# A change to a kernel

A Trainium2 kernel in raw Bass. Each change is traced through the code before it is run; then its result is given, and at the end why.

## The inputs

From the reference program:

~~~python
D_MODEL = 1024
BATCH = 1
SEQ = 256
DEPTH = 1
HEAD_DIM = 64
FOX_HEADS = 8
DIFF_HEADS = 4
FOX_WIDTH = FOX_HEADS * HEAD_DIM
DIFF_WIDTH = DIFF_HEADS * 2 * HEAD_DIM
MIX_WIDTH = FOX_WIDTH + DIFF_WIDTH
IN_WIDTH = 3 * FOX_WIDTH + FOX_HEADS + 3 * DIFF_WIDTH
D_FF = ((8 * D_MODEL // 3 + 255) // 256) * 256
BLOCK_Q = 128
EPS = 1e-6
PLE_DIM = 256
SGU_CHUNK = 128
SGU_GROUPS = 8
SGU_WIDTH = D_MODEL
SGU_GROUP_DIM = SGU_WIDTH // SGU_GROUPS
ATT_HEADS = 16
ATT_WIDTH = ATT_HEADS * HEAD_DIM
MOBA_BLOCK = 256
MOBA_TOPK = 3
Q_CHUNK = 64
REL_BUCKETS = 32
REL_MAX_DIST = 1024
D_FF_2 = 4 * D_MODEL
SPLITS = (SGU_WIDTH, SGU_WIDTH, ATT_WIDTH, ATT_WIDTH, ATT_WIDTH, D_MODEL, D_MODEL)
IN_COLS = sum(SPLITS)
_gather_blocks = jax.vmap(jax.vmap(lambda blocks, idx: blocks[idx]))
_drawn_inputs = setup_inputs
def setup_inputs(seed=0):
    out = dict(first_inputs(seed))
    for name, value in second_inputs(seed + 1).items():
        if name != "x":
            out[name + "_2"] = value
    return out
def setup_inputs(seed=0):
    import zlib
    import numpy as np
    out = dict(_drawn_inputs(seed))
    spreads = {}
    factors = {'ln1_g': 8.0,
     'ln2_g': 8.0,
     'b_f': 8.0,
     'fox_qk_g': 8.0,
     'diff_qk_g': 8.0,
     'diff_lam': 3.128,
     'diff_norm_g': 25.732,
     'ln_v_g_2': 41.912,
     'ln_v_b_2': 64.0,
     'norm_ple_g_2': 200.0,
     'norm_mix_g_2': 8.0,
     'b_sgu_spatial_2': 8.0,
     'rel_bias_2': 27.093,
     'norm_ffn_g_2': 8.0,
     'p_2': 8.0,
     'w_ple_gate_2': 8.0,
     'w_ple_proj_2': 8.0}
    for name, (base, spread) in spreads.items():
        noise = np.random.default_rng([zlib.crc32(name.encode()), seed]).standard_normal(out[name].shape)
        drawn = base * np.exp(spread * noise) if base else spread * noise
        out[name] = __import__('jax').numpy.asarray(drawn.astype(out[name].dtype))
    for name, factor in factors.items():
        out[name] = (out[name] * factor).astype(out[name].dtype)
    return out
~~~

## The kernel

This version passes the check below. Parts that the changes do not touch are left out, as marked.

~~~python
from contextlib import ExitStack
from math import exp as _exp
import numpy as np
import concourse.bass as bass
from concourse import mybir
F32 = mybir.dt.float32
F32R = mybir.dt.float32r
ALU = mybir.AluOpType
ACT = mybir.ActivationFunctionType
AX = mybir.AxisListType.X
P = 128
D = 1024
S = 256
TB = S // P
KC = D // P
HD = 64
FOX, DIFF, MOBA = 8, 4, 16
W = 512
DFF = 2816
DFF2 = 4096
EPS = 1e-6
MASKED = -1e30
BUCKETS = 32
LAM_INIT = 0.8 - 0.6 * _exp(0.0)
SKEW = 384
RAW, SPL = 4, 3
C_ID, C_MASK, C_ALIBI, C_HOT = 0, 128, 384, 1408
C_ALL = C_HOT + SKEW
V_C, V_LN1, V_LN2, V_MIX, V_FFN, V_PLE, V_BS, V_QK, V_DN = 0, 8, 16, 24, 32, 40, 48, 56, 60
V_ALL = 61
PAIRS = FOX // 2 + DIFF + MOBA // 2
FOX_P, DIFF_P = FOX // 2, DIFF
BETWEEN = {"fox": (3, 1, 2, 1, 1), 2: (3, 2, 1, 0, 2), 3: (3, 0, 2, 1, 1),
           "diff": (0, 1, 1, 2, 2), 7: (1, 1, 1, 0, 2), "moba": (2, 0, 1, 0, 1)}
def kind_of(u):
    return "fox" if u < FOX_P else "diff" if u < FOX_P + DIFF_P else "moba"
def plan():
    tiles, slabs, order = [], [], []
    def tile(name, n, chunks, operand, width=W):
        tiles.append(dict(name=name, n=n, K=chunks, operand=operand, width=width))
        return len(tiles) - 1
    def slab(T, weight, col, k0, chunks=4, width=W):
        s = len(slabs)
        slabs.append(dict(weight=weight, row=k0 * P, chunks=chunks, col=col, cols=width))
        return [("piece", dict(T=T, k=k0 + j, slab=s, off=j * width, first=j == 0, last=j == chunks - 1))
                for j in range(chunks)]
    def whole(name, n, weight, col, operand, width=W):
        T = tile(name, n, KC, operand, width)
        return slab(T, weight, col, 0, 4, width) + slab(T, weight, col, 4, 4, width) + [("evac", T)]
    def long(name, n, weight, operand, chunks):
        T = tile(name, n, chunks, operand)
        out = []
        for k0 in range(0, chunks, 4):
            out += slab(T, weight, n * W, k0, min(4, chunks - k0))
        return out + [("evac", T)]
    def halves(name, weight, col, operand, ahead, between, after=()):
        Ts = [tile(name, n, KC, operand) for n in range(2)]
        out = slab(Ts[0], weight, col, 0) + ahead + slab(Ts[1], weight, col + W, 0) + between
        for n, T in enumerate(Ts):
            out += slab(T, weight, col + n * W, 4) + [("evac", T)] + (after[n] if after else [])
        return out
    def insert(items, *at):
        out = list(items)
        for pos, steps in sorted(at, reverse=True, key=lambda x: x[0]):
            out[pos:pos] = steps
        return out
    def attention(us, filler, late=()):
        filler = list(filler)
        def fill(n):
            out = []
            while n > 0 and filler:
                it = filler.pop(0)
                out.append(it)
                n -= it[0] in ("piece", "ada")
            while filler and filler[0][0] not in ("piece", "ada"):
                out.append(filler.pop(0))
            return out
# ... lines 78 to 96 left out
    def turns(kind, n, pairs):
        return [("turn", (kind, n, h)) for h in pairs]
    def parts(kind, n, pairs):
        return [("part", (kind, n, h)) for h in pairs]
    ada = [("ada", j) for j in range(3 * KC)]
    order += [("cond", 0), ("sums", (0, 0)), ("sums", (0, 1)), ("norm", 0)]
    order += ada[:4] + [("mod", 0), *turns("norm", 0, (0, 1)), ("split", None), *parts("norm", 0, (0, 1))]
    fox = [tile("fox", n, KC, "h") for n in range(2)]
    order += insert(slab(fox[0], "w_in", 0, 0), *[(1 + j, [ada[4 + j]]) for j in range(4)])
    order += insert(slab(fox[1], "w_in", W, 0), (1, [("mod", 1), *turns("norm", 0, (2, 3))]))
    order += parts("norm", 0, (2, 3)) + [("vectors", 0), ("setup", 0), ("relbias", 0)]
    order += slab(fox[0], "w_in", 0, 4) + [("evac", fox[0])]
# ... lines 109 to 188 left out
TILES, SLABS, ORDER, TURNS = plan()
assert [p["slab"] for kind, p in ORDER if kind == "piece" and p["first"]] == list(range(len(SLABS)))
LAST_SLAB = {p["T"]: p["slab"] for kind, p in ORDER if kind == "piece"}
STREAM = [it for it in ORDER if it[0] in ("split", "ada")]
STREAM_AT = {it: n for n, it in enumerate(STREAM)}
def transfers(it):
    return 2 if it[0] == "ada" and it[1] < KC else 1
def spread(ap, n):
    return bass.AP(tensor=ap.tensor, offset=ap.offset, ap=[list(d) for d in ap.ap] + [[0, n]])
def backwards(ap):
    d = [list(x) for x in ap.ap]
    step, n = d[-1]
    return bass.AP(tensor=ap.tensor, offset=ap.offset + step * (n - 1), ap=d[:-1] + [[-step, n]])
def twice(ap):
    d = [list(d) for d in ap.ap]
    return bass.AP(tensor=ap.tensor, offset=ap.offset, ap=[d[0], [0, TB], d[1]])
def slabs_before(step, operand):
    n = 0
    for it in ORDER:
        if it == step:
            return n
        if it[0] == "piece" and it[1]["last"] and TILES[it[1]["T"]]["operand"] == operand:
            n = it[1]["slab"] + 1
    raise ValueError(step)
def turned_head(u, i):
    k = kind_of(u)
    if k == "fox":
        return 2 * u + i
    if k == "diff":
        return FOX + u - FOX_P
    return FOX + DIFF + 2 * (u - FOX_P - DIFF_P) + i
def pair_of_turned(j):
    if j < FOX:
        return j // 2
    if j < FOX + DIFF:
        return FOX_P + j - FOX
    return FOX_P + DIFF_P + (j - FOX - DIFF) // 2
def build(nc, A, out):
    ctx = ExitStack()
    with ctx:
        def sem(name):
            return ctx.enter_context(nc.semaphore(name))
        def sb(name, shape, dt=F32, where=None):
            return (where or ctx).enter_context(nc.sbuf_tensor(name, shape, dt))
        PS = ctx.enter_context(nc.psum_tensor("PS", [P, 8, W], F32))
        skew = nc.dram_tensor("skew_dram", [MOBA, SKEW], F32, kind="Internal")
        raw = sb("raw", [P, RAW, 4 * W])
        whi = sb("whi", [P, SPL, 4 * W], F32R)
        wlo = sb("wlo", [P, SPL, 4 * W], F32R)
        hT = sb("hT", [P, 2, KC, S], F32R)
        qT = sb("qT", [P, 2, 2, 2, S], F32R)
        gk = ExitStack()
        kT = sb("kT", [P, 2, 2, S], F32R, gk)
        gk.close()
        pin = sb("pin", [P, TB, W])[:, :, 0:2 * P]
        x = sb("x", [P, TB, D])
        con = sb("con", [P, C_ALIBI])
        identr = sb("identr", [P, P], F32R)
        col = sb("col", [P, V_ALL + 3])
        cond32 = sb("cond32", [P, KC, 32])
        lam = sb("lam", [P, 6])
        expo = sb("expo", [P, 16])
        mod = sb("mod", [P, 3, W])
        nmax = sb("nmax", [P, 2 * PAIRS, TB])
        lsum = sb("lsum", [P, 2 * PAIRS, TB])
        rinv = sb("rinv", [P, 2 * PAIRS, TB])
        nss = sb("nss", [P, 6, TB, 2])
        nrs = sb("nrs", [P, 6, TB])
        nrs2 = sb("nrs2", [P, 6, TB])
        ident = con[:, C_ID:C_ID + P]
        mask = con[:, C_MASK:C_MASK + 2 * P]
        g = ExitStack()
        tok1 = sb("tok1", [P, 6, TB, W], F32, g)
        sq = sb("sq", [P, TB, W], F32, g)
        mixT = sb("mixT", [P, 2, KC, S], F32R, g)
        alibi = sb("alibi", [P, DIFF, 2 * P], F32, g)
        AB = sb("AB", [P, 4, KC], F32, g)
        wfg = sb("wfg", [P, KC, FOX], F32, g)
        wfgs = sb("wfgs", [P, 2, KC, FOX], F32R, g)
        bf = sb("bf", [FOX, 1], F32, g)
        fgt = sb("fgt", [FOX, 4, S], F32, g)
        ones = sb("ones", [FOX, S], F32, g)
        cumq = sb("cumq", [P, TB, FOX], F32, g)
        ncum = sb("ncum", [P, 2, S], F32R, g)
        hss = sb("hss", [P, 4, TB * 8], F32, g)
        hrs = sb("hrs", [P, 4, TB * 8], F32, g)
        dss = sb("dss", [P, TB * DIFF], F32, g)
        drs = sb("drs", [P, TB * DIFF], F32, g)
        g1row = tok1[:, 0].rearrange("p t w -> p (t w)")
        gg = ExitStack()
        vec = sb("vec", [V_ALL, P], F32, gg)
        lamb = sb("lamb", [P, 4, HD], F32, gg)
        lprod = sb("lprod", [P, 2, HD], F32, gg)
        cond = sb("cond", [P, 2, KC], F32, gg)
        hot = sb("hot", [BUCKETS + 1, SKEW], F32, gg)
        table = sb("table", [BUCKETS + 1, MOBA], F32, gg)
        relrow = sb("relrow", [MOBA, SKEW], F32, gg)
        gg.close()
        gg = ExitStack()
        _ = sb("setup_space", [P, 2048], F32, gg)
        xn1 = sb("xn1", [P, TB, D], F32, gg)
        aff1 = sb("aff1", [P, 4, S], F32, gg)
        gg.close()
        gg = ExitStack()
        _2 = sb("cond_space", [P, 2048], F32, gg)
        sc1 = sb("sc1", [P, 2, 2, 3 * P], F32, gg)
        pt1 = sb("pt1", [P, 2, 3 * P], F32, gg)
        od = sb("od", [P, TB, W], F32, gg)
        mcum = sb("mcum", [P, 2, 3 * P], F32, gg)
        gg.close()
        g.close()
        g = ExitStack()
        hidT1 = sb("hidT1", [P, 2, DFF // P, S], F32R, g)
        hid1 = sb("hid1", [P, 2, TB, W], F32, g)
        th1 = sb("th1", [P, TB, W], F32, g)
        xnb = sb("xnb", [P, TB, D], F32, g)
        affb = sb("affb", [P, 4, S], F32, g)
        g2row = sb("g2row", [P, D], F32, g)
        tmpb = affb[:, :, :].rearrange("p c s -> p (c s)").rearrange("p (t w) -> p t w", t=TB)
        g.close()
        g = ExitStack()
        tok2 = sb("tok2", [P, 3, TB, D], F32, g)
        ub = sb("ub", [P, TB, D], F32, g)
        vb = sb("vb", [P, TB, D], F32, g)
        toep = sb("toep", [P, MOBA, 2 * P], F32, g)
        sc2 = sb("sc2", [P, 2, 2, 3 * P], F32, g)
        pt2 = sb("pt2", [P, 2, 3 * P], F32, g)
        wsT = sb("wsT", [P, 8, P], F32, g)
        ws = sb("ws", [P, 8, P], F32, g)
        th2 = ws[:, :, :].rearrange("p g s -> p (g s)").rearrange("p (t w) -> p t w", t=TB)
        ybT = sb("ybT", [P, S], F32, g)
        bn = sb("bn", [P, TB, 2, 6], F32, g)
        mv = sb("mv", [P, TB, 2], F32, g)
        vrs = sb("vrs", [P, TB], F32, g)
        lngb = toep[:, 0:8, :].rearrange("p h k -> p (h k)").rearrange("p (a d) -> p a d", a=2)
        g.close()
        g = ExitStack()
        hid2 = sb("hid2", [P, 2, TB, W], F32, g)
        xnc = sb("xnc", [P, TB, D], F32, g)
        gg = ExitStack()
        hidT2 = sb("hidT2", [P, 2, DFF2 // P, S], F32R, gg)
        gg.close()
        pp = sb("pp", [P, TB, D], F32, g)
        gfin = sb("gfin", [P, D], F32, g)
        fin = sb("fin", [P, TB, D], F32, g)
        thp = sb("thp", [P, 2, TB, W], F32, g)
        pT = qT[:, 0]
        g.close()
        raw_in = [sem(f"raw_in{i}") for i in range(RAW)]
        hi_made, lo_made = sem("hi_made"), sem("lo_made")
        ada_used = sem("ada_used")
        gemm_done = sem("gemm_done")
        cond_in, vec_in, x_in, setup_in = sem("cond_in"), sem("vec_in"), sem("x_in"), sem("setup_in")
        bias_in, gate_w_in, alibi_in = sem("bias_in"), sem("gate_w_in"), sem("alibi_in")
        c_ps, c_col, vec_ps, col_made, cond_th, cond_made = sem("c_ps"), sem("c_col"), sem("vec_ps"), sem("col_made"), sem("cond_th"), sem("cond_made")
        zeroed, expo_made, ident_made = sem("zeroed"), sem("expo_made"), sem("ident_made")
        rel_ps, rel_row, rel_out, rel_in = sem("rel_ps"), sem("rel_row"), sem("rel_out"), sem("rel_in")
        table_set, lam_dot, lam_exp, lam_made = sem("table_set"), sem("lam_dot"), sem("lam_exp"), sem("lam_made")
        mod_in, mod_T, ab_made = sem("mod_in"), sem("mod_T"), sem("ab_made")
        g_ps, g1_row, g2_row = sem("g_ps"), sem("g1_row"), sem("g2_row")
        sums_made, norm_rs = sem("sums_made"), sem("norm_rs")
        xn_act, xn_dve = sem("xn_act"), sem("xn_dve")
        turned, turn_aff, turn_hi, turn_lo = sem("turned"), sem("turn_aff"), sem("turn_hi"), sem("turn_lo")
# ... lines 352 to 357 left out
        mcum_in, score_ps, smax, exp_done = sem("mcum_in"), sem("score_ps"), sem("smax"), sem("exp_done")
# ... lines 359 to 361 left out
        drs_made, od_made = sem("drs_made"), sem("od_made")
        ybT_in, back_ps, yb_in = sem("ybT_in"), sem("back_ps"), sem("yb_in")
        scaled, x_done, hid_in, hid2_in = sem("scaled"), sem("x_done"), sem("hid_in"), sem("hid2_in")
        relu_in, gate_th, ga_th, ple_th = sem("relu_in"), sem("gate_th"), sem("ga_th"), sem("ple_th")
# ... lines 366 to 374 left out
        def slab_view(t, slot, s):
            m = SLABS[s]
            return t[:, slot, 0:m["chunks"] * m["cols"]]
        def landed(eng, it):
            n = STREAM_AT[it]
            eng.wait_ge(raw_in[n % RAW], 16 * sum(transfers(STREAM[m]) for m in range(n % RAW, n + 1, RAW)))
            return n % RAW
        def bank0(T):
            return 2 * (T % 2)
        def tile_ps(T):
            return PS[:, bank0(T):bank0(T) + TB, 0:TILES[T]["width"]]
        def complete(eng, T):
            eng.wait_ge(gemm_done, LAST_SLAB[T] + 1)
# ... lines 388 to 401 left out
        def turn_bank(q):
            return 4 + (q % 4 if q >= 4 else q % 2)
        def turn_of(key):
            kind, n, h = key
            c = slice(h * 2 * P, (h + 1) * 2 * P)
            if kind == "norm":
                if n >= 2:
                    return x[:, :, c], ((x_done, 2 * (2 * n - 1 + h // 2)),), hT, 2 * h
                return (xn1, xnb)[n][:, :, c], ((xn_act, n + 1), (xn_dve, n + 1)), hT, 2 * h
            if kind == "diff":
                return od[:, :, c], ((od_made, 1),), mixT, 4 + 2 * h
            if kind == "merge":
                return tok2[:, 0, :, n * W + h * 2 * P:n * W + (h + 1) * 2 * P], ((merged, n + 1),), hT, 4 * n + 2 * h
# ... lines 415 to 417 left out
        def is_affine(key):
            return key[0] == "norm" and key[1] < 2
        def affine(key):
            h = 2 * (key[2] % 2)
            return (aff1, affb)[key[1]][:, h:h + 2, :]
        def gain_of(key, c):
            kind, n, h = key
            if kind == "norm" and n >= 2:
                v = (V_MIX, V_FFN, V_PLE)[n - 2] + 2 * h + c
                return col[:, v:v + 1]
            if kind == "diff":
                return col[:, V_ALL + 2:V_ALL + 3]
            return 0.5 if kind == "merge" else None
        def heads_of(u):
            k = kind_of(u)
            if k == "moba":
                c = (u - FOX_P - DIFF_P) * P
                return tok2[:, 0, :, c:c + P], tok2[:, 1, :, c:c + P], 0.125, 1.0, (tok2_in, 4)
            j = 0 if k == "fox" else 3
            c = (u if k == "fox" else u - FOX_P) * P
            gq, gk = (V_ALL, V_QK + 1) if k == "fox" else (V_ALL + 1, V_QK + 3)
            return (tok1[:, j, :, c:c + P], tok1[:, j + 1, :, c:c + P],
                    col[:, gq:gq + 1], col[:, gk:gk + 1], (qk_ready, 2 if k == "fox" else 4))
        def scores_sb(u):
            return (sc2 if kind_of(u) == "moba" else sc1)[:, u % 2]
        def probs_T(u):
            return pt2 if kind_of(u) == "moba" else pt1
        def heads_bank(u):
            return 7 if kind_of(u) == "moba" else 4
        def grow_bank(i):
            return (5, 6)[i]
        def scratch_of(n):
            return (xn1, xnb, xnb, xnc, xnc, fin)[n]
        NSETUP = 5
        NROWS = 10
        QB = ((0, P), (P, 3 * P))
        block = ctx.enter_context(nc.Block())
        @block.sync
        def _(sp):
            sp.dma_start(vec[V_C:V_C + KC, :], A["c"].rearrange("a (r q) -> (a r) q", q=P)).then_inc(cond_in, 16)
            sp.dma_start(vec[V_LN1:V_LN1 + KC, :], A["ln1_g"].rearrange("a (r q) -> (a r) q", q=P)).then_inc(cond_in, 16)
            sp.dma_start(con[:, C_ID:C_ID + P], A["constants"][:, C_ID:C_ID + P]).then_inc(cond_in, 16)
            for n, it in enumerate(STREAM):
                if n == 2:
                    sp.dma_start(x[:, :, :], A["x"][0].rearrange("(t p) d -> p t d", p=P)).then_inc(x_in, 16)
                if n >= RAW:
                    kind, i = STREAM[n - RAW]
                    if kind == "ada":
                        sp.wait_ge(ada_used, i + 1)
                    else:
                        sp.wait_ge(lo_made, i + 1)
                if it[0] == "ada":
                    pack, k = divmod(it[1], KC)
                    w, dst = A["w_ada"], raw[:, n % RAW, :]
                    if pack == 0:
                        half, k = divmod(k, 4)
                        for c in range(2):
                            r = (2 * k + c) * P
                            src = w[0, r:r + P, 0:2 * D].rearrange("p (j w) -> p j w", j=2)[:, :, half * W:(half + 1) * W]
                            sp.dma_start(dst[:, 2 * c * W:2 * (c + 1) * W].rearrange("p (j w) -> p j w", j=2), src
                                         ).then_inc(raw_in[n % RAW], 16)
                        continue
                    src = w[0, k * P:(k + 1) * P, pack * 4 * W:(pack + 1) * 4 * W]
                else:
                    m = SLABS[it[1]]
                    src = A[m["weight"]][0, m["row"]:m["row"] + m["chunks"] * P,
                                         m["col"]:m["col"] + m["cols"]].rearrange("(c p) n -> p c n", p=P)
                    dst = slab_view(raw, n % RAW, it[1]).rearrange("p (c n) -> p c n", c=m["chunks"])
                sp.dma_start(dst, src).then_inc(raw_in[n % RAW], 16)
            for t in range(TB):
                sp.wait_ge(out_made, t + 1)
                sp.dma_start(out[0, t * P:(t + 1) * P, :], fin[:, t, :]).then_inc(out_done, 16)
            sp.wait_ge(out_done, 16 * TB)
        @block.tensor
        def _(pe):
            reader = {}
            def take(*banks):
                for b in banks:
                    for s, v in reader.pop(b, ()):
                        pe.wait_ge(s, v)
            def products(out_ap, pairs):
                for n, (a, b) in enumerate(pairs):
                    last = pe.matmul(out_ap, a, b, start=(n == 0), stop=(n == len(pairs) - 1))
                return last
# ... lines 502 to 519 left out
            def operand(T, k, t):
                name = TILES[T]["operand"]
                big = hidT1 if TILES[T]["K"] == DFF // P else hidT2
                src = {"h": hT, "mix": mixT, "p": pT, "hid": big}[name]
                return src[:, 0, k, t * P:(t + 1) * P], src[:, 1, k, t * P:(t + 1) * P]
            for it in ORDER:
                kind, i = it
                if kind == "piece":
# ... lines 528 to 535 left out
                    operand_ready(T, k)
                    wh = whi[:, s % SPL, off:off + width]
                    wl = wlo[:, s % SPL, off:off + width]
                    for t in range(TB):
# ... lines 540 to 690 left out
                elif kind == "values":
# ... lines 692 to 704 left out
                    else:
                        for n in range(2):
                            j = turned_head(u, n)
                            pe.wait_ge(probs_sb, j + 1)
                            if kd == "fox":
                                pe.wait_ge(tok_in, 3)
                                v = tok1[:, 2, :, u * P + n * HD:u * P + (n + 1) * HD]
                            else:
                                pe.wait_ge(tok2_in, 6)
# ... lines 714 to 717 left out
                            last = pe.matmul(o[:, P:S], v[:, 1, :], pt[:, j % 2, S:S + P], start=False, stop=True)
                        reader[5] = [(mix_lo, u + 1)] if kd == "fox" else [(ybT_in, u - FOX_P - DIFF_P + 1)]
                    last.then_inc(value_ps, 1)
                elif kind == "back":
                    m = i - FOX_P - DIFF_P
                    take(4)
                    pe.wait_ge(ybT_in, m + 1)
                    for t in range(TB):
                        last = pe.transpose(PS[:, 4, t * P:(t + 1) * P], ybT[:, t * P:(t + 1) * P], ident)
                    last.then_inc(back_ps, 1)
                    reader[4] = [(yb_in, m + 1)]
# ... lines 729 to 735 left out
                elif kind == "sgu":
# ... lines 737 to 740 left out
                    for gr in range(4 * i, 4 * i + 4):
                        o = (gr % 2) * S
                        last = pe.matmul(PS[:, b + gr % 4 // 2, o:o + S].rearrange("p (t c) -> p t c", t=TB),
                                         wsT[:, gr, :], vb[:, :, gr * P:(gr + 1) * P], start=True, stop=True)
                    last.then_inc(sgu_ps, 1)
                    reader[b] = reader[b + 1] = [(ya_in, i + 1)]
# ... lines 747 to 756 left out
        def _(act):
            own = 0
            for it in ORDER:
                kind, i = it
                if kind == "split":
                    slot = landed(act, it)
                    if i >= SPL:
                        act.wait_ge(gemm_done, i - SPL + 1)
                    act.activation(slab_view(whi, i % SPL, i), slab_view(raw, slot, i), ACT.Copy).then_inc(hi_made, 1)
                elif kind == "cond":
                    act.wait_ge(c_col, 1)
# ... lines 768 to 776 left out
                    act.dma_start(wfg[:, :, :], A["w_in"][0, :, 3 * W:3 * W + FOX].rearrange("(c p) h -> p c h", p=P)
                                  ).then_inc(gate_w_in, 16)
                    act.dma_start(alibi[:, :, :], A["constants"][:, C_ALIBI:C_HOT].rearrange("p (h k) -> p h k", h=DIFF)
                                  ).then_inc(alibi_in, 16)
                elif kind == "setup":
                    act.wait_ge(lam_dot, 1)
                    act.activation(lam[:, 2:4], lam[:, 0:2], ACT.Exp).then_inc(lam_exp, 1)
                    act.wait_ge(gate_w_in, 16)
                    act.activation(wfgs[:, 0], wfg[:, :, :], ACT.Copy).then_inc(wfg_hi, 1)
                elif kind == "grow":
                    act.wait_ge(g_ps, i + 1)
                    row = g1row if i == 0 else g2row[:, :]
                    act.activation(row.rearrange("p (j w) -> p j w", j=2), PS[:, grow_bank(i):grow_bank(i) + 2, :], ACT.Copy
                                   ).then_inc((g1_row, g2_row)[i], 1)
                elif kind == "sums":
                    n, h = i
                    if n == 0:
                        act.wait_ge(x_in, 16)
                    if n == 1:
                        act.wait_ge(rel_out, 16)
                    for t in range(TB):
                        if n:
                            act.wait_ge(x_done, 2 * (2 * n - 2 + h) + t + 1)
                        act.activation(scratch_of(n)[:, t, h * W:(h + 1) * W], x[:, t, h * W:(h + 1) * W],
                                       ACT.Square, accum_out=nss[:, n, t, h:h + 1]).then_inc(sums_made, 1)
                elif kind == "norm" and i < 2:
                    act.wait_ge(norm_rs, i + 1)
                    act.activation((xn1, xnb)[i][:, 0, :], x[:, 0, :], ACT.Copy, scale=nrs[:, i, 0:1]).then_inc(xn_act, 1)
                elif kind == "part" or kind == "turn" and not is_affine(i):
                    q = TURNS[i]
                    _, _, dst, c0 = turn_of(i)
                    b = turn_bank(q)
                    hi = dst[:, 0, c0:c0 + 2, :]
                    if dst is hT and slabs_before(it, "h"):
                        act.wait_ge(gemm_done, slabs_before(it, "h"))
                    if kind == "part":
                        act.wait_ge(turn_aff, q_affine(i) + 1)
                        act.activation(hi, affine(i), ACT.Copy).then_inc(turn_hi, 1)
                    else:
                        act.wait_ge(turned, q + 1)
                        gain = gain_of(i, 0)
                        if gain is None or isinstance(gain, float):
                            act.activation(hi.rearrange("p c s -> p (c s)"), PS[:, b, :], ACT.Copy,
                                           scale=1.0 if gain is None else gain).then_inc(turn_hi, 1)
                        else:
                            for c in range(2):
                                last = act.activation(hi[:, c, :], PS[:, b, c * S:(c + 1) * S], ACT.Copy,
                                                      scale=gain_of(i, c))
                            last.then_inc(turn_hi, 1)
# ... lines 826 to 831 left out
                elif kind == "logf":
                    act.wait_ge(cum_made, 1)
                    act.wait_ge(zeroed, 2)
                    act.activation(ncum[0:FOX, 0, :], fgt[:, 3, :], ACT.Copy, scale=-1.0).then_inc(ncum_hi, 1)
                elif kind == "heads":
                    u, slot = i, i % 2
# ... lines 838 to 842 left out
                    for n in range(2):
                        r = slice(n * HD, (n + 1) * HD)
                        act.activation(qT[r, slot, 0, n, :], PS[r, heads_bank(u), 0:S], ACT.Copy,
                                       scale=gq if isinstance(gq, float) else gq[r, :])
                    act.activation(kT[:, slot, 0, :], PS[:, heads_bank(u), S:2 * S], ACT.Copy, scale=gk).then_inc(heads_hi, 1)
                elif kind == "scores":
                    sc = scores_sb(i)
# ... lines 850 to 853 left out
                            act.activation(sc[:, n, c0:c1], sc[:, n, c0:c1], ACT.Exp, bias=nmax[:, a, t:t + 1],
                                           scale=-1.0, accum_out=lsum[:, a, t:t + 1]).then_inc(exp_done, 1)
                elif kind == "probsT":
                    u, n = i
                    j = turned_head(u, n)
                    act.wait_ge(probs_ps, j + 1)
                    if j >= 2:
                        act.wait_ge(value_ps, pair_of_turned(j - 2) + 1)
                    act.activation(probs_T(u)[:, j % 2, :], PS[:, 4, 0:3 * P], ACT.Copy).then_inc(probs_sb, 1)
                elif kind == "values":
                    u, kd = i, kind_of(i)
                    act.wait_ge(value_ps, u + 1)
                    if kd == "fox":
                        act.activation(mixT[:, 0, u, :], PS[:, 5, 0:S], ACT.Copy).then_inc(mix_hi, 1)
                    elif kd == "moba":
                        m = u - FOX_P - DIFF_P
                        if m >= 1:
                            act.wait_ge(back_ps, m)
                        act.activation(ybT[:, :], PS[:, 5, 0:S], ACT.Copy).then_inc(ybT_in, 1)
                    else:
                        h = u - FOX_P
                        act.wait_ge(od_in, h + 1)
                        for t in range(TB):
                            c = t * DIFF + h
                            last = act.activation(sq[:, t, h * P:(h + 1) * P], PS[:, 5, t * P:(t + 1) * P], ACT.Square,
                                                  accum_out=dss[:, c:c + 1])
                        last.then_inc(dsq_in, 1)
                elif kind == "spatial":
                    act.wait_ge(ws_ps, 1)
                    act.activation(wsT[:, :, :].rearrange("p (b g) s -> p b (g s)", b=2), PS[:, 4:6, :], ACT.Copy
                                   ).then_inc(ws_T, 1)
                elif kind == "pT":
                    act.wait_ge(p_ps, 1)
                    act.activation(pT[:, 0].rearrange("p c s -> p (c s)"), PS[:, 4, :], ACT.Copy).then_inc(p_hi, 1)
                elif kind == "evac":
                    T = i
                    name, n, width = TILES[T]["name"], TILES[T]["n"], TILES[T]["width"]
                    ps, cols = tile_ps(T), slice(n * W, (n + 1) * W)
                    rs, half_rs = nrs, nrs2
                    def rows(out, func, factor, n):
                        act.wait_ge(norm_rs, n + 1)
                        for t in range(TB):
                            last = act.activation(out[:, t, :], PS[:, bank0(T) + t, :], func, scale=factor[:, n, t:t + 1])
                        return last
                    if name in ("fox", "diff", "v", "u", "q", "k", "vatt", "ga", "gb", "gate", "ff1", "ple_proj", "ple"):
                        complete(act, T)
                    if name in ("fox", "diff"):
                        j = n + (0 if name == "fox" else 3)
                        act.activation(tok1[:, j], ps, ACT.Copy).then_inc(tok_in, 1)
                        if n < 2:
                            m = n + (0 if name == "fox" else 2)
# ... lines 905 to 911 left out
                    elif name in ("q", "k", "vatt"):
                        j = ("q", "k", "vatt").index(name)
                        rows(tok2[:, j, :, cols], ACT.Copy, rs, 2).then_inc(tok2_in, 1)
                    elif name == "ga":
                        if n == 0:
# ... lines 917 to 932 left out
                    elif name == "ple_proj":
                        act.activation(pp[:, :, cols], ps, ACT.Copy).then_inc(pp_in, 1)
                    elif name == "ple":
                        act.wait_ge(norm_rs, 5)
# ... lines 937 to 940 left out
        def _(dve):
            own = [0]
            def then(ins):
                ins.then_inc(dve_step, 1)
                own[0] += 1
                dve.wait_ge(dve_step, own[0])
            def whole(t):
                return t.bitcast(F32)
            dve.memset(table[BUCKETS:BUCKETS + 1, :], MASKED).then_inc(table_set, 1)
            for it in ORDER:
                kind, i = it
                if kind == "split":
                    slot = landed(dve, it)
                    dve.wait_ge(hi_made, i + 1)
                    if i >= SPL:
                        dve.wait_ge(gemm_done, i - SPL + 1)
                    dve.tensor_tensor(slab_view(wlo, i % SPL, i), slab_view(raw, slot, i),
                                      whole(slab_view(whi, i % SPL, i)), ALU.subtract).then_inc(lo_made, 1)
                elif kind == "cond":
                    dve.wait_ge(c_ps, 1)
# ... lines 961 to 992 left out
                elif kind == "ada" and (i % KC == KC - 1 or i == 3):
# ... lines 994 to 996 left out
                    if i < KC:
                        half = i // 4
                        r = slice(64 * half, 64 * half + 64)
                        dve.tensor_tensor(mod[r, 0, :], PS[r, 7 - half, :], mod[r, 0, :], ALU.add).then_inc(mod_in, 1)
                    else:
                        pack = i // KC
                        dve.tensor_tensor(mod[:, pack, :], PS[:, 7, :], mod[:, pack, :], ALU.add).then_inc(mod_in, 1)
                elif kind == "mod":
                    dve.wait_ge(mod_T, i + 1)
# ... lines 1006 to 1013 left out
                        def columns(b, j0):
                            return PS[:, b, :].rearrange("p (c j r) -> p j c r", c=4, j=4)[:, j0:j0 + 2, :, 0]
# ... lines 1016 to 1024 left out
                elif kind == "final":
                    dve.wait_ge(gfin_in, 16)
                    for t in range(TB):
                        dve.wait_ge(norm_rs, 6 + t)
                        dve.scalar_tensor_tensor(out=fin[:, t, :], in0=x[:, t, :], scalar=nrs[:, 5, t:t + 1],
                                                 in1=gfin[:, :], op0=ALU.mult, op1=ALU.mult).then_inc(out_made, 1)
                elif kind == "turn" and is_affine(i):
# ... lines 1032 to 1042 left out
                elif kind in ("part", "turn"):
# ... lines 1044 to 1054 left out
                    else:
                        dve.wait_ge(turn_hi, q + 1)
                        gain = gain_of(i, 0)
                        if gain is None or isinstance(gain, float):
                            dve.scalar_tensor_tensor(out=lo.rearrange("p c s -> p (c s)"), in0=PS[:, b, :],
                                                     scalar=1.0 if gain is None else gain,
                                                     in1=hi.rearrange("p c s -> p (c s)"),
                                                     op0=ALU.mult, op1=ALU.subtract).then_inc(turn_lo, 1)
# ... lines 1063 to 1068 left out
                elif kind == "fgate":
                    dve.wait_ge(fg_ps, 1)
                    dve.tensor_scalar(fgt[:, 0, :], PS[0:FOX, 6, 0:S], bf[:, :], None, ALU.add).then_inc(fg_abs, 1)
                    dve.wait_ge(fg_abs, 1)
                    dve.scalar_tensor_tensor(out=fgt[:, 1, :], in0=fgt[:, 0, :], scalar=-1.0, in1=fgt[:, 0, :],
# ... lines 1074 to 1088 left out
                elif kind == "unit":
                    j = (0, 1, 3, 4)[i]
                    dve.wait_ge(hrs_made, i + 1)
                    dve.wait_ge(tok_in, j + 1)
                    t = tok1[:, j].rearrange("p t (h d) -> p (t h) d", d=HD)
                    dve.tensor_tensor(t, t, spread(hrs[:, i, :], HD), ALU.mult).then_inc(qk_ready, 1)
                elif kind == "heads":
                    u, slot = i, i % 2
                    _, _, gq, gk, _ = heads_of(u)
                    dve.wait_ge(heads_ps, u + 1)
                    dve.wait_ge(heads_hi, u + 1)
                    for n in range(2):
                        r = slice(n * HD, (n + 1) * HD)
                        dve.scalar_tensor_tensor(out=qT[r, slot, 1, n, :], in0=PS[r, heads_bank(u), 0:S],
                                                 scalar=gq if isinstance(gq, float) else gq[r, :],
                                                 in1=whole(qT[r, slot, 0, n, :]), op0=ALU.mult, op1=ALU.subtract)
                    dve.scalar_tensor_tensor(out=kT[:, slot, 1, :], in0=PS[:, heads_bank(u), S:2 * S], scalar=gk,
                                             in1=whole(kT[:, slot, 0, :]), op0=ALU.mult, op1=ALU.subtract
                                             ).then_inc(heads_lo, 1)
                elif kind == "scores":
                    u, kd, sc = i, kind_of(i), scores_sb(i)
                    for n in range(2):
                        a = 2 * u + n
                        dve.wait_ge(score_ps, a + 1)
                        if u >= 2 and (kd != "moba" or kind_of(u - 2) == "moba"):
                            dve.wait_ge(probs_ps, turned_head(u - 2, n if kind_of(u - 2) != "diff" else 0) + 1)
                        if kd == "fox":
                            if a == 0:
                                dve.wait_ge(setup_in, 16 * NSETUP)
                                dve.wait_ge(cumq_in, 1)
                            if a >= 2:
                                dve.wait_ge(smax, 2 * (a - 2) + 2)
                            dve.tensor_scalar(mcum[:, a % 2, 0:P], mask[:, P:2 * P], cumq[:, 0, a:a + 1], None, ALU.add)
                            dve.tensor_scalar(mcum[:, a % 2, P:3 * P], mask, cumq[:, 1, a:a + 1], None, ALU.add
                                              ).then_inc(mcum_in, 1)
                            dve.wait_ge(mcum_in, a + 1)
                            bias = [mcum[:, a % 2, c0:c1] for c0, c1 in QB]
                        elif kd == "diff":
                            dve.wait_ge(alibi_in, 16)
                            bias = [alibi[:, u - FOX_P, P:2 * P], alibi[:, u - FOX_P, :]]
# ... lines 1129 to 1139 left out
                    for n in range(2):
# ... lines 1141 to 1143 left out
                        if kd == "fox":
                            for t, (c0, c1) in enumerate(QB):
                                last = dve.tensor_scalar(sc[:, n, c0:c1], sc[:, n, c0:c1], rinv[:, a, t:t + 1], None,
                                                         ALU.mult)
                            last.then_inc(fox_p, 1)
                    if kd == "diff":
                        a = 2 * u
                        if u == FOX_P:
                            dve.wait_ge(lam_made, 1)
                        then(dve.tensor_scalar(rinv[:, a + 1, :], rinv[:, a + 1, :], lam[:, 4:5], None, ALU.mult))
                        for t, (c0, c1) in enumerate(QB):
                            last = dve.tensor_scalar(sc[:, 1, c0:c1], sc[:, 1, c0:c1], rinv[:, a + 1, t:t + 1], None,
                                                     ALU.mult)
                        then(last)
                        for t, (c0, c1) in enumerate(QB):
                            last = dve.scalar_tensor_tensor(out=sc[:, 0, c0:c1], in0=sc[:, 0, c0:c1],
                                                            scalar=rinv[:, a, t:t + 1], in1=sc[:, 1, c0:c1],
                                                            op0=ALU.mult, op1=ALU.subtract)
                        last.then_inc(diff_p, 1)
                elif kind == "values":
                    u, kd = i, kind_of(i)
                    if kd == "fox":
                        dve.wait_ge(value_ps, u + 1)
                        dve.wait_ge(mix_hi, u + 1)
                        dve.tensor_tensor(mixT[:, 1, u, :], PS[:, 5, 0:S], whole(mixT[:, 0, u, :]), ALU.subtract
                                          ).then_inc(mix_lo, 1)
                    elif kd == "diff":
                        h = u - FOX_P
                        dve.wait_ge(value_ps, u + 1)
                        dve.tensor_copy(od[:, :, h * P:(h + 1) * P], PS[:, 5, 0:S].rearrange("p (t d) -> p t d", t=TB)
                                        ).then_inc(od_in, 1)
                elif kind == "diffnorm":
                    dve.wait_ge(drs_made, 1)
                    dve.wait_ge(od_in, DIFF)
                    o = od[:, :, :].rearrange("p t (h d) -> p (t h) d", h=DIFF)
                    dve.tensor_tensor(o, o, spread(drs[:, :], P), ALU.mult).then_inc(od_made, 1)
                elif kind == "back":
                    m = i - FOX_P - DIFF_P
                    dve.wait_ge(back_ps, m + 1)
                    inv = rinv[:, 2 * i:2 * i + 2, :].rearrange("p n t -> p t n")
                    dve.tensor_tensor(tok2[:, 0, :, m * P:(m + 1) * P].rearrange("p t (n d) -> p t n d", n=2),
                                      PS[:, 4, 0:S].rearrange("p (t n d) -> p t n d", t=TB, n=2), spread(inv, HD),
                                      ALU.mult).then_inc(yb_in, 1)
                elif kind == "layernorm":
                    dve.wait_ge(v_in, 2)
                    for t in range(TB):
                        for h in range(2):
                            last = dve.bn_stats(bn[:, t, h, :], vb[:, t, h * W:(h + 1) * W])
                    then(last)
                    for t in range(TB):
                        last = dve.bn_aggr(mv[:, t, :], bn[:, t].rearrange("p h s -> p (h s)"))
                    last.then_inc(mv_made, 1)
                    dve.wait_ge(mv_made, 1)
# ... lines 1197 to 1225 left out
                elif kind == "evac":
                    T = i
# ... lines 1228 to 1234 left out
                    elif name in ("w_out", "down"):
# ... lines 1236 to 1238 left out
                        if name == "w_out":
                            dve.wait_ge(dsq_in, DIFF)
                        if n:
                            dve.wait_ge(x_done, 2 * m)
# ... lines 1243 to 1288 left out
        def _(pool):
            own = [0]
            def then(ins):
                ins.then_inc(pool_step, 1)
                own[0] += 1
                pool.wait_ge(pool_step, own[0])
            def inverse_root(dst, sums, width):
                then(pool.tensor_scalar(dst, sums, 1.0 / width, EPS, ALU.mult, ALU.add))
                n = dst.shape[-1]
                return pool.tensor_tensor(dst, dst, expo[:, 0:n], ALU.pow)
# ... lines 1299 to 1316 left out
            for it in ORDER:
                kind, i = it
                if kind == "relbias":
                    pool.wait_ge(rel_row, 1)
                    pool.dma_start(skew.ap(), relrow[:, :]).then_inc(rel_out, 16)
                elif kind == "final":
                    for t in range(TB):
                        c = slice(t, t + 1)
                        pool.wait_ge(sums_made, 4 * 5 + 2 + t + 1)
                        then(pool.tensor_tensor(nss[:, 5, c, 0], nss[:, 5, c, 0], nss[:, 5, c, 1], ALU.add))
                        inverse_root(nrs[:, 5, c], nss[:, 5, c, 0], D).then_inc(norm_rs, 1)
                elif kind == "norm":
                    n = i
                    pool.wait_ge(sums_made, 4 * n + 4)
                    then(pool.tensor_tensor(nss[:, n, :, 0], nss[:, n, :, 0], nss[:, n, :, 1], ALU.add))
                    last = inverse_root(nrs[:, n, :], nss[:, n, :, 0], D)
# ... lines 1333 to 1356 left out
                elif kind == "diffnorm":
                    pool.wait_ge(dsq_in, DIFF)
                    inverse_root(drs[:, :], dss[:, :], 2 * HD).then_inc(drs_made, 1)
                elif kind == "spatial":
# ... lines 1361 to 1363 left out
                elif kind == "layernorm":
# ... lines 1365 to 1372 left out
                    pool.wait_ge(vn_made, TB)
                    pool.wait_ge(rel_out, 16)
                    pool.dma_start(toep[:, :, :], bass.AP(tensor=skew, offset=0,
                                                          ap=[[1, P], [SKEW, MOBA], [1, 2 * P]])).then_inc(rel_in, 16)
def q_affine(key):
    return 4 * key[1] + key[2]
# ... lines 1379 to 1394 left out
_INS = ["x", "c", "ln1_g", "ln2_g", "w_ada", "b_ada", "w_in", "b_f", "fox_qk_g", "diff_qk_g", "diff_lam",
# ... lines 1396 to 1398 left out
def kernel(**inputs):
# ... lines 1400 to 1403 left out
    for name in _INS + ["constants"]:
        a = constants() if name == "constants" else np.ascontiguousarray(inputs[name])
        arrays[f"in_{name}"] = a
        args[name] = nc.dram_tensor(f"in_{name}", a.shape, mybir.dt.from_np(a.dtype), kind="ExternalInput").ap()
    result = nc.dram_tensor("out_x", (1, S, D), F32, kind="ExternalOutput").ap()
# ... lines 1409 to 1412 left out
~~~

## The check

Each version is built for the chip and then run in the instruction-level simulator with its race detector on. The run must end, and the outputs must be finite and agree with the reference within bounds. A version can fail by a data race, a semaphore race, a deadlock, NaN or inf, wrong values, a read of memory that it has not written, or a refusal by the build. The simulator fills memory that was never written with NaN and refuses most reads of bytes that still belong to an earlier tile. The race detector takes semaphore waits and drains, with what follows from them, as order. Queue order serves between TensorE's matmuls and transposes, except in the row-tile case below; on another engine it does not order a compute instruction's write after an earlier compute instruction's read, whatever the distance. It also counts as data races, when nothing orders them, two engines on one PSUM bank and 32-partition quadrant, reads included; two matmuls from different row tiles of one tiling mode into one bank and quadrant; and two Pool instructions in which different Q7 cores both read or both write the same 16 partitions, the cores being counted from each operand's start partition. A wait on an engine's compute instruction covers its earlier compute instructions. Most reads of SBUF or PSUM bytes last written under another tensor's name are refused, padding included.

## Change 1, to the kernel above

~~~diff
--- before.py
+++ after.py
@@ -23,7 +23,7 @@
 BUCKETS = 32
 LAM_INIT = 0.8 - 0.6 * _exp(0.0)
 SKEW = 384
-RAW, SPL = 4, 3
+RAW, SPL = 5, 3
 C_ID, C_MASK, C_ALIBI, C_HOT = 0, 128, 384, 1408
 C_ALL = C_HOT + SKEW
 V_C, V_LN1, V_LN2, V_MIX, V_FFN, V_PLE, V_BS, V_QK, V_DN = 0, 8, 16, 24, 32, 40, 48, 56, 60
@@ -260,6 +260,9 @@
         g = ExitStack()
         tok1 = sb("tok1", [P, 6, TB, W], F32, g)
         sq = sb("sq", [P, TB, W], F32, g)
+        gg = ExitStack()
+        aff1 = sb("aff1", [P, 4, S], F32, gg)
+        gg.close()
         mixT = sb("mixT", [P, 2, KC, S], F32R, g)
         alibi = sb("alibi", [P, DIFF, 2 * P], F32, g)
         AB = sb("AB", [P, 4, KC], F32, g)
@@ -274,6 +277,7 @@
         hrs = sb("hrs", [P, 4, TB * 8], F32, g)
         dss = sb("dss", [P, TB * DIFF], F32, g)
         drs = sb("drs", [P, TB * DIFF], F32, g)
+        od = tok1[:, 1]
         g1row = tok1[:, 0].rearrange("p t w -> p (t w)")
         gg = ExitStack()
         vec = sb("vec", [V_ALL, P], F32, gg)
@@ -287,13 +291,11 @@
         gg = ExitStack()
         _ = sb("setup_space", [P, 2048], F32, gg)
         xn1 = sb("xn1", [P, TB, D], F32, gg)
-        aff1 = sb("aff1", [P, 4, S], F32, gg)
         gg.close()
         gg = ExitStack()
-        _2 = sb("cond_space", [P, 2048], F32, gg)
+        _2 = sb("cond_space", [P, 1024], F32, gg)
         sc1 = sb("sc1", [P, 2, 2, 3 * P], F32, gg)
         pt1 = sb("pt1", [P, 2, 3 * P], F32, gg)
-        od = sb("od", [P, TB, W], F32, gg)
         mcum = sb("mcum", [P, 2, 3 * P], F32, gg)
         gg.close()
         g.close()
@@ -316,7 +318,7 @@
         wsT = sb("wsT", [P, 8, P], F32, g)
         ws = sb("ws", [P, 8, P], F32, g)
         th2 = ws[:, :, :].rearrange("p g s -> p (g s)").rearrange("p (t w) -> p t w", t=TB)
-        ybT = sb("ybT", [P, S], F32, g)
+        ybT = wsT[:, 0:2, :].rearrange("p g s -> p (g s)")
         bn = sb("bn", [P, TB, 2, 6], F32, g)
         mv = sb("mv", [P, TB, 2], F32, g)
         vrs = sb("vrs", [P, TB], F32, g)
@@ -324,7 +326,6 @@
         g.close()
         g = ExitStack()
         hid2 = sb("hid2", [P, 2, TB, W], F32, g)
-        xnc = sb("xnc", [P, TB, D], F32, g)
         gg = ExitStack()
         hidT2 = sb("hidT2", [P, 2, DFF2 // P, S], F32R, gg)
         gg.close()
@@ -446,8 +447,10 @@
             return 7 if kind_of(u) == "moba" else 4
         def grow_bank(i):
             return (5, 6)[i]
-        def scratch_of(n):
-            return (xn1, xnb, xnb, xnc, xnc, fin)[n]
+        def squares_of(n, t, h):
+            if n in (3, 4):
+                return mod[:, t, :]
+            return (xn1, xnb, xnb, None, None, fin)[n][:, t, h * W:(h + 1) * W]
         NSETUP = 5
         NROWS = 10
         QB = ((0, P), (P, 3 * P))
@@ -794,10 +797,12 @@
                         act.wait_ge(x_in, 16)
                     if n == 1:
                         act.wait_ge(rel_out, 16)
+                    if n in (3, 4):
+                        act.wait_ge(sums_made, 4 * n + 2 * h)
                     for t in range(TB):
                         if n:
                             act.wait_ge(x_done, 2 * (2 * n - 2 + h) + t + 1)
-                        act.activation(scratch_of(n)[:, t, h * W:(h + 1) * W], x[:, t, h * W:(h + 1) * W],
+                        act.activation(squares_of(n, t, h), x[:, t, h * W:(h + 1) * W],
                                        ACT.Square, accum_out=nss[:, n, t, h:h + 1]).then_inc(sums_made, 1)
                 elif kind == "norm" and i < 2:
                     act.wait_ge(norm_rs, i + 1)
@@ -869,7 +874,7 @@
                         m = u - FOX_P - DIFF_P
                         if m >= 1:
                             act.wait_ge(back_ps, m)
-                        act.activation(ybT[:, :], PS[:, 5, 0:S], ACT.Copy).then_inc(ybT_in, 1)
+                        act.activation(ybT, PS[:, 5, 0:S], ACT.Copy).then_inc(ybT_in, 1)
                     else:
                         h = u - FOX_P
                         act.wait_ge(od_in, h + 1)
@@ -1107,6 +1112,8 @@
                                              ).then_inc(heads_lo, 1)
                 elif kind == "scores":
                     u, kd, sc = i, kind_of(i), scores_sb(i)
+                    if u == 0:
+                        dve.wait_ge(rel_out, 16)
                     for n in range(2):
                         a = 2 * u + n
                         dve.wait_ge(score_ps, a + 1)
@@ -1175,7 +1182,7 @@
                 elif kind == "diffnorm":
                     dve.wait_ge(drs_made, 1)
                     dve.wait_ge(od_in, DIFF)
-                    o = od[:, :, :].rearrange("p t (h d) -> p (t h) d", h=DIFF)
+                    o = od.rearrange("p t (h d) -> p (t h) d", h=DIFF)
                     dve.tensor_tensor(o, o, spread(drs[:, :], P), ALU.mult).then_inc(od_made, 1)
                 elif kind == "back":
                     m = i - FOX_P - DIFF_P
~~~

### Trace

1. The hunks in order.
 - `RAW` 4 to 5: `raw` gains a slot, `raw_in` gains a semaphore.
 - `aff1` moves in front of `mixT`, in a scope closed before `mixT`.
 - `od` becomes `tok1[:, 1]`.
 - `aff1` and `od` leave the nested scopes; `cond_space` goes 2048 to 1024 floats, so `sc1`, `pt1`, `mcum` move.
 - `ybT` becomes `wsT[:, 0:2]`.
 - `xnc` goes, so `hidT2`, `pp`, `gfin`, `fin`, `thp` move down 8192 B.
 - `squares_of` replaces `scratch_of`; norms 3 and 4 use `mod[:, t, :]`, with a wait on `sums_made`.
 - ACT writes `ybT` as an AP; DVE waits `rel_out` at scores u=0; `od.rearrange` replaces `od[:, :, :]`.

2. Space, bytes per partition. Permanent: raw 40960, whi and wlo 49152, hT 16384, qT 8192, kT/pin 4096, x 8192, con 1536, identr 512, col 256, cond32 1024, lam 24, expo 64, mod 6144, nmax/lsum/rinv 768, nss/nrs/nrs2 192. Sum 137496. The Trainium skill's SBUF page gives about 208 KiB usable, leaving about 75300.
 - Group 1: 57860 in `g`; nested 5248, 16384 (8192+8192) or 16384 (4096+6144+3072+3072). Peak 74244.
 - Group 2: 45056+8192+4096+8192+4096+4096 = 73728.
 - Group 3: 24576+8192+8192+16384+6144+3072+4096+4096+96+16+8 = 74872.
 - Group 4: 8192+65536 = 73728.
 The worst total is 212368, about 460 below the limit. Rounding a few small tensors to 32 B costs some tens of bytes. It fits.

3. RAW ring. Does reuse still wait for the right reader? At n=5, `STREAM[n - RAW]` is entry 0, and SP waits `ada_used` i+1 or `lo_made` i+1. `lo_made` follows DVE's `dve.wait_ge(hi_made, i + 1)`, so ACT's read is covered too. `landed` sums `transfers` over n % 5, n % 5 + 5, ..., n: slot 0 with an `ada` of pack 0 first needs 32, then 32 plus the next entry's 16 or 32. Each refill is issued only after the preceding landing was consumed, so full counts are unambiguous. The wait at the middle and last entries has the same form, always five behind. No cycle is introduced by a deeper ring.

4. `aff1` under `mixT`. It is 4096 B, covering `mixT[:, 0, 0..3]`. Could a fox value overwrite `aff1` while DVE still forms the low part? ACT writes `mixT[:, 0, u, :]` after `act.wait_ge(value_ps, u + 1)`. Value u=0 needs `tok_in` from the fox GEMM, whose operand `hT` is made by `turn_hi` and `turn_lo` from `aff1`. `operand_ready` is left out; the GEMM's need for both halves is otherwise visible in `operand`. The chain completes both readers first. `mixT` chunks are rewritten under their own name before `w_out` reads them. Closed.

5. `sc1`, `pt1`, `mcum`, offsets in the nested area. First scope: vec 0-512, lamb to 1536, lprod to 2048, cond to 2112, hot to 3648, table to 3712, relrow 3712-5248. `sc1` is now 4096-10240, so its slot 0 meets `relrow`. Can DVE write it while Pool's DMA reads `relrow`? The DMA is `pool.dma_start(skew.ap(), relrow[:, :]).then_inc(rel_out, 16)`, and the new `dve.wait_ge(rel_out, 16)` sits before every write of u=0. The DMA page of the Trainium skill makes the full 16 mean completion. `relbias` is in ORDER ahead of the first fox slab's second half, so the wait can be met. ACT's exponentials follow DVE.
 `sc1`, `pt1` and `mcum` also meet `xn1`, 8192-16384. Its PE transposes precede `score_ps` on PE, and that wait covers earlier instructions. That overlap is ordered.

6. The same area against group 2, offsets in the group: sc1 61956-68100, pt1 68100-71172, mcum 71172-74244; xnb 57344-65536, affb to 69632, g2row 69632-73728. `xnb` is first written by norm-1 squares after `x_done` 1, which follows w_out's GEMM and hence all probability transposes. `affb` comes later still. `g2row` now meets `pt1` slot 1, last read by PE in values u=7, j=11. ACT writes it after `act.wait_ge(g_ps, i + 1)`. Is g_ps 2 after values 7? The ORDER entry for that grow is in left-out lines. Before the change `g2row` already lay over `sc1` slot 1, which u=7 uses, and over `pt1` slot 0, which j=10 uses, so its place was already bound behind the probability transposes of u=7 and the values of u=6. Printed lines show no fault.

7. `od` in `tok1[:, 1]`. Those bytes hold fox keys. DVE writes them at diff values, h=0, after `value_ps` 5. The counter reaches 5 only past fox values 0..3, each following its heads transpose and scores, so PE's key reads are finished. `unit` on DVE is covered through `qk_ready`, PE and `value_ps`. `g1row` is `tok1[:, 0]`, separate; diff rows are j = 3 to 5. The rearrange merges t stride 512 with h = 4 × 128, so its view is legal. `hidT1` later covers these bytes after w_out consumed the turned `od`. This alias is ordered for h=0, a middle h and h=3 alike.

8. `ybT` in `wsT[:, 0:2]`, 256 floats. Writer: ACT after `value_ps` u+1; from m=1 also `back_ps` m. The former holder is read by PE: `wsT[:, gr, :]` with gr 0 and 1 at `sgu` 0. If `sgu` 0 precedes moba values 8 on PE, `value_ps` covers it; the reverse would destroy the spatial weights. ORDER there is left out. `lngb` shares `toep`, and Pool loads `toep` only after `vn_made`, so layernorm, which makes sgu's operand, must precede moba scores; this favours sgu being early but does not itself prove it. PE reads `ybT` as [P, 128] slices, shapes unchanged, bytes last written through `wsT`.

9. Squares into `mod`. Norm 3, h=0 waits `sums_made` 12, all of norms 0..2; h=1 waits 14, covering both writes of h=0. Norm 4 waits 16 and 18. Within a call t=0 and t=1 use different rows, so ACT's write-after-write is ordered. `mod` was last needed for modulation and gain rows; norm 3 starts after `x_done` 9, beyond both first-block residuals that consumed them. A 512-float output matches its input. Norm 5 keeps `fin`.

10. Group 4 shift. `pp`, `gfin`, `fin`, `thp` and `hidT2` all drop 8192, so their mutual overlaps are identical. `hidT2` now reaches `tok2` from 8192, but it follows ff1's GEMM, which follows w_out of block two and the merge. Norms 3 and 4 turn from `x`, so `xnc` leaves no printed reader.

11. The forecast is a pass. The riskiest access is ACT's `ybT` write over `wsT`, held by `act.wait_ge(value_ps, u + 1)` provided sgu is earlier on PE; next is `g2row` over `pt1`. The one new overlap visible in print, `sc1` on `relrow`, is closed by `dve.wait_ge(rel_out, 16)`.

Verdict before the run: it passes the check (chance of passing: 81 in 100).

### Result

The version passed the check.

## Why change 1 passed

A near version failed with a data race:

~~~text
RaceCondition: Single-core race (core 0)
WRITE(sc1) without proper synchronization with prior op READ(relrow) that updates rel_out to 16, but this WRITE only waited on rel_out >= 0. The prior op is SDMA packets on SWDGE queue 0 (qPoolDynamic) engines 0,1,2,3,4,5,6,7,8,9,10,11,12,13,14,15 (#13 on engine 0).
Prior Instruction I-7747 :  PL DMACopy wait:S[rel_row]>=1 out=[dt.float32@skew_dram_set:[[384, 16], [1, 384]]] in=[dt.float32@relrow_set:[[384, 16], [1, 384]]] queue=qPoolDynamic mode=Copy oob_is_err=True cce_op=AluOpType.bypass single_packet=False ant_dge_precooked=False  update:S[rel_out]+=16
[cut]
~~~

From that version to this one:

~~~diff
--- before.py
+++ after.py
@@ -1113,4 +1113,6 @@
                 elif kind == "scores":
                     u, kd, sc = i, kind_of(i), scores_sb(i)
+                    if u == 0:
+                        dve.wait_ge(rel_out, 16)
                     for n in range(2):
                         a = 2 * u + n
~~~

The weakest place is the moved score buffer. Shrinking `cond_space` from 2048 to 1024 floats puts `sc1` at bytes 4096–10240 of the nested area, and `relrow` lies at 3712–5248, so slot 0 (4096–7168) covers part of it. In the kernel before the change `sc1` began at 8192, past the end of `relrow`; placement protected it there.

`relrow` is read late by `pool.dma_start(skew.ap(), relrow[:, :]).then_inc(rel_out, 16)`. The other waits of DVE at u = 0 that are printed (`score_ps`, `setup_in`, `cumq_in`, `mcum_in`) say nothing about that DMA. The printed ACT wait on `rel_out` belongs to norm 1 and comes after the fox scores.

The near version lacks only `if u == 0: dve.wait_ge(rel_out, 16)`. Its message names the pair: a write of `sc1` against the DMA's read of `relrow`, with `rel_out >= 0` all that was waited on. With the wait ahead of u = 0, all DVE score writes follow the full count.

The rule that decides is the checker's, stated with the check: a compute instruction's write needs a semaphore wait or an explicit drain, or what follows from them, after an earlier read of the same bytes by a DMA or another engine. The Trainium skill's DMA page adds that only the full 16 means the transfer is done.

On a chip. No chip run of this version is shown, and a pass in the simulator leaves that open.

The trace in hindsight. The forecast was right. Step 5 decided it: it placed `sc1` at 4096–10240 on `relrow` 3712–5248 and named the `rel_out` wait. The byte sums recount as written. Step 11 is false in "The one new overlap visible in print": `pt1` slot 1 at 69636–71172 now lies inside `g2row` 69632–73728, which step 6 had itself found. Steps 6 and 8 rested on left-out ORDER lines, and step 4 partly on `operand_ready`; the pass settles the doubts of steps 6 and 8 for the checker, and the fit in space of step 2.

To carry over. When shrinking a spacer moves a buffer onto another scope's bytes, recompute the offsets and list every late reader of those bytes, DMAs included. The compute engine that first writes there needs a wait on the full completion count of such a DMA, or other waits or drains from which its completion follows.
